# A change to a kernel

A Trainium2 kernel in raw Bass. Each change is traced through the code before it is run; then its result is given, and at the end why.

## The inputs

From the reference program:

~~~python
D_MODEL = 1024
BATCH = 1
SEQ = 256
DEPTH = 2
GRID_W = 64
CTX_LEN = 256
D_FF = 2816
MIX_W = D_MODEL
A_W = MIX_W // 2
B_W = MIX_W - A_W
GMLP_GROUPS = 4
GMLP_CH = A_W // GMLP_GROUPS
GMLP_CHUNK = 128
HGRN_HEADS = 4
HGRN_K = B_W // HGRN_HEADS
HGRN_V = B_W // HGRN_HEADS
HGRN_CHUNK = 64
IN_W = 2 * A_W + 5 * B_W
N_MOD = 9
EPS = 1e-6
POS_THETA = 10000.0
_first_inputs = first_inputs
_narrow_inputs = first_inputs
HEAD_DIM = 128
BLOCK = 128
NEG_INF = -1e30
RET_HEADS = D_MODEL // 256
RET_DK = 128
RET_DV = 256
RET_CHUNK = 128
RET_THETA = 10000.0
SWA_HEADS = D_MODEL // HEAD_DIM
SWA_KV_HEADS = 2
WINDOW = 128
T5_BUCKETS = 32
T5_MAX_DIST = 128
AX_HEADS = D_MODEL // HEAD_DIM
AX_KV_HEADS = 2
AX_THETA = 10000.0
D_FF_2 = 4 * D_MODEL
N_EVEN = (DEPTH + 1) // 2
N_ODD = DEPTH // 2
RET_Q = RET_HEADS * RET_DK
RET_V = RET_HEADS * RET_DV
SWA_Q = SWA_HEADS * HEAD_DIM
SWA_KV = SWA_KV_HEADS * HEAD_DIM
EVEN_IN = 2 * RET_Q + 2 * RET_V + SWA_Q + 2 * SWA_KV
def setup_inputs(seed=0):
    out = dict(first_inputs(seed))
    for name, value in second_inputs(seed + 1).items():
        if name != "x":
            out[name + "_2"] = value
    return out
def setup_inputs(seed=0):
    import zlib
    import numpy as np
    out = dict(_drawn_inputs(seed))
    spreads = {}
    factors = {'norm_mix_2': 3.181,
     'ret_norm_2': 8.0,
     'swa_q_norm_2': 8.0,
     'swa_k_norm_2': 8.0,
     'swa_sink_2': 8.0,
     't5_table_2': 4.087,
     'ax_q_norm_2': 8.0,
     'ax_k_norm_2': 8.0,
     'norm_mlp_2': 3.478}
    for name, (base, spread) in spreads.items():
        noise = np.random.default_rng([zlib.crc32(name.encode()), seed]).standard_normal(out[name].shape)
        drawn = base * np.exp(spread * noise) if base else spread * noise
        out[name] = __import__('jax').numpy.asarray(drawn.astype(out[name].dtype))
    for name, factor in factors.items():
        out[name] = (out[name] * factor).astype(out[name].dtype)
    return out
~~~

## The kernel

This version passes the check below. Parts that the changes do not touch are left out, as marked.

~~~python
from contextlib import ExitStack
import numpy as np
import concourse.bass as bass
from concourse import mybir
from concourse.alu_op_type import AluOpType as ALU
F32 = mybir.dt.float32
F32R = mybir.dt.float32r
U8 = mybir.dt.uint8
ACT = mybir.ActivationFunctionType
AXX = mybir.AxisListType.X
P = 128
D = 1024
KB = D // P
NL = 256
# ... lines 15 to 17 left out
SLOT = KB * 256
EPS = 1e-6
NEG = -1.0e30
TINY = 1.0e-19
LEVELS = 7
# ... lines 23 to 33 stand in the diff
    _at += _n
PRM_N = _at
def plan_slots():
    plan, slot, unit, ada = [], 0, 0, ADA_START
    def phase(kind, slots, units, rate=0, **more):
        nonlocal slot, unit, ada
        plan.append(dict(kind=kind, slot=slot, slots=slots, unit=unit, units=units, ada=ada, rate=rate, **more))
        slot += slots
        unit += units
        ada += min(rate * slots, ADA_UNITS - ada)
    norm = 0
    def do_norm(**more):
        nonlocal norm
        plan.append(dict(kind="norm", index=norm, slot=slot, unit=unit, ada=ada, **more))
        norm += 1
    def ffn(l, which, rate, tokens):
        do_norm(gain=("g_ffn1", "g_ffn2")[which], layer=l, mods=(0 + 6 * which, 1 + 6 * which), tokens=tokens,
                first=(l == 0 and which == 0))
        for t, nb in enumerate(THIRDS):
            if l + which == 0 and t:
                plan.append(dict(kind=("", "setup_loads", "setup")[t]))
            phase("ffn_up", nb, nb, rate, tokens=tokens, blocks=nb, layer=l, third=t)
            if t == 0:
                plan.append(dict(kind="gate", layer=l, mod=2 + 6 * which, half=True, ada=ada))
            phase("down", 4, 4, rate, tokens=tokens, kin=nb, gate=2 + 6 * which, layer=l, per=1, first=(t == 0))
    for l in range(2):
        both, lat = 512, (512 if l == 0 else 256)
# ... lines 61 to 63 left out
        plan.append(dict(kind="mixer", layer=l, unit=unit))
        plan.append(dict(kind="gate", layer=l, mod=5, half=False, ada=ada))
# ... lines 66 to 72 left out
        plan.append(dict(kind="even" if l == 0 else "odd", slot=slot, unit=unit))
# ... lines 74 to 78 left out
    for this, after in zip(plan, plan[1:] + [dict(kind=None)]):
# ... lines 80 to 137 left out
class Tally:
    def __init__(self, eng):
        self.eng, self.n, self.squares = eng, {}, 0
    def at(self, sem):
        return self.n.get(id(sem), 0)
    def skip(self, sem, by=1):
        self.n[id(sem)] = self.at(sem) + by
    def take(self, sem, by=1):
        self.skip(sem, by)
        self.eng.wait_ge(sem, self.at(sem))
def build(nc, T):
    ctx = ExitStack()
    with ctx:
        base = [nc.sbuf_base + (-nc.sbuf_base) % 64]
        def place(name, shape, dt=F32, at=None):
            size = int(np.prod(shape[1:])) * (1 if dt == U8 else 4)
            if at is None:
                at = base[0]
                base[0] += size + (-size) % 32
                assert base[0] <= nc.sbuf_usable_end, (name, base[0])
            return nc.alloc_sbuf_tensor_at(name, shape, dt, offset=at)
        def room(nbytes):
            at = base[0]
            base[0] += nbytes
            assert base[0] <= nc.sbuf_usable_end, base[0]
            return at
        def sem(name):
            return ctx.enter_context(nc.semaphore(name))
        X = place("X", [P, KB, 512])
        aH, aG, aZ, aT = room(32768), room(32768), room(57344), room(8192)
        HH = place("HH", [P, KB, 512], F32R, aH)
        HL = place("HL", [P, KB, 512], F32R, aH + 16384)
        GH = place("GH", [P, KB, 512], F32R, aG)
        GL = place("GL", [P, KB, 512], F32R, aG + 16384)
# ... lines 172 to 191 stand in the diff
        BS = place("BS", [P, 4, P])
# ... lines 193 to 196 left out
        LG = place("LG", [P, 3, 8])
# ... lines 198 to 204 stand in the diff
        BREL = place("BREL", [8, 512], F32, aZ + 15424)
        Ztm = place("Ztm", [P, 4, 4, 512], F32, aZ)
        Zfm = place("Zfm", [P, 3, 4, 512], F32, aZ + 32768)
        assert 32768 + 24576 == 57344
        V, I = Ztm[:, 0], Ztm[:, 3]
        KK = Ztm[:, 1:3]
        U, Q, OG = Zfm[:, 0], Zfm[:, 1], Zfm[:, 2]
        LF = [place("LF0", [P, 4, 512], F32, aZ), place("LF1", [P, 4, 512], F32, aZ + 32768)]
        GHI = place("GHI", [P, 2, 4, 512], F32R, aH)
        GLO = place("GLO", [P, 2, 4, 512], F32R, aH + 16384)
        E = [place("E0", [P, 8, P], F32, aZ), place("E1", [P, 8, P], F32, aZ + 4096)]
        KF = place("KF", [P, 2, 4, P], F32, aZ + 32768)
        KS = place("KS", [P, 4, P], F32, aZ + 32768 + 4096)
        KE = [place("KE0", [P, 4, P], F32, aZ + 32768 + 4096), place("KE1", [P, 4, P], F32, aZ + 32768 + 6144)]
        DIAG = place("DIAG", [P, 4, 512], F32, aZ)
        T8 = place("T8", [P, 4, 512], F32, aT)
# ... lines 221 to 227 stand in the diff
        VA = Z2[:, 8:16, :].rearrange("p (b c) t -> p b (c t)", b=2)
        DK = place("DK", [P, 4, 512], F32, aZ + 36864)
        TB = place("TB", [P, HEADS, 384], F32, aZ + 36864 + 8192)
# ... lines 231 to 237 left out
        TAB = place("TAB", [P, 2048], F32, aM)
# ... lines 239 to 245 stand in the diff
        w_landed = [sem("w_landed0"), sem("w_landed1")]
# ... lines 247 to 254 stand in the diff
        t5_ready, brel_mm, brel_ready = sem("t5_ready"), sem("brel_mm"), sem("brel_ready")
        bias_stored, bias_landed = sem("bias_stored"), sem("bias_landed")
        x_ready = sem("x_ready")
        sq_ready, sq_used = sem("sq_ready"), sem("sq_used")
        var_ready, std_ready = sem("var_ready"), sem("std_ready")
        t_ready, hh_ready, h_ready = sem("t_ready"), sem("hh_ready"), sem("h_ready")
        gh_ready, gl_ready = sem("gh_ready"), sem("gl_ready")
        dve_chain, act_chain = sem("dve_chain"), sem("act_chain")
        dve_to_act, act_to_dve = sem("dve_to_act"), sem("act_to_dve")
        dve_to_pe, act_to_pe = sem("dve_to_pe"), sem("act_to_pe")
        pe_to_dve, pe_to_act = sem("pe_to_dve"), sem("pe_to_act")
        ws_landed, lb_landed, tab_landed = sem("ws_landed"), sem("lb_landed"), sem("tab_landed")
        bc_landed, out_done = sem("bc_landed"), sem("out_done")
        arg_ready, exp_ready = sem("arg_ready"), sem("exp_ready")
        lr_ready, lr_used = sem("lr_ready"), sem("lr_used")
        ps_ready, kt_ready, kf_ready = sem("ps_ready"), sem("kt_ready"), sem("kf_ready")
        o_ready, o_read = sem("o_ready"), sem("o_read")
        ke_ready, u_ready, state_ready = sem("ke_ready"), sem("u_ready"), sem("state_ready")
        mods_read = sem("mods_read")
        gate_made, gate_read = sem("gate_made"), sem("gate_read")
# ... lines 275 to 287 left out
        def cols(ap, m):
# ... lines 289 to 301 stand in the diff
            if ph["kind"] == "in_even":
                return 2 if 4 <= i < 8 or i == 17 else 0
            return 2 if ph["kind"] == "in_odd" and i == 5 else 0
        CHAIN = [(0, 2, 3, False), (1, 3, 2, False), (0, 3, 0, True), (1, 2, 1, True), (0, 0, 1, True), (1, 1, 0, True)]
# ... lines 306 to 318 stand in the diff
            first_ada(1)
            sp.dma_start(X[:, :, NL:2 * NL], T["ctx"].rearrange("(k p) t -> p k t", p=P)).then_inc(x_landed, 16)
            for i in range(2, 7):
# ... lines 322 to 329 stand in the diff
                sp.dma_start(HOT[:], T["c_hot"]).then_inc(hot_landed, 16)
                sp.dma_start(T5[0:32, :], T["t5"]).then_inc(hot_landed, 16)
                stage(0)
            def stage(l):
                sp.dma_start(WS[:], T["ws"][l]).then_inc(ws_landed, 16)
                sp.dma_start(BS[:], T["bs"][l].partition_broadcast(P).rearrange("p (g t) -> p g t", g=4))\
                    .then_inc(ws_landed, 16)
            def tables(ph):
                for p in range(2):
# ... lines 339 to 344 stand in the diff
            def bounds(ph):
                sp.wait_ge(mm_done, ph["slot"])
# ... lines 347 to 356 stand in the diff
                if "slots" in ph:
                    def body(it, ph=ph, first=False):
                        for j in range(2):
                            slot = it * 2 + (ph["slot"] + j)
                            if not first:
                                sp.wait_ge(lo_ready, slot * 2 + 2)
                                weight_load(slot, j)
                            if ph["kind"] == "in_even" and it == 2 and j == 0:
# ... lines 365 to 372 stand in the diff
                if ph["kind"] == "gate" and ph["layer"] == 0 and ph["mod"] == 8:
                    sp.wait_ge(gate_made, 1)
                    stage(1)
            sp.wait_ge(bank_read[0], END_UNIT + BANK_CREDIT)
            sp.wait_ge(bank_read[1], END_UNIT + BANK_CREDIT)
            sp.dma_start(T["out"].rearrange("(k p) t -> p k t", p=P), X[:, :, 0:NL]).then_inc(out_done, 16)
            sp.wait_ge(out_done, 16)
        @block.tensor
        def _(pe):
# ... lines 382 to 385 left out
                return pe.matmul(out, a_lo, b_hi, start=False, stop=stop)
# ... lines 387 to 402 stand in the diff
                    if each is not None:
# ... lines 404 to 423 left out
            def column_sums(out, start=True, stop=True, N=512):
                n.take(sq_ready)
                buf = S2[:, n.squares % 2, 0:N]
                n.squares += 1
                pe.matmul(out, ones, buf, start=start, stop=stop).then_inc(sq_used, 1)
            def norm(ph):
                N = ph["tokens"]
                early = 0 if ph["first"] or ph.get("after_final") else 6
                if ph["first"]:
                    first_rows(0)
                for kb in range(early, KB):
# ... lines 435 to 447 stand in the diff
            def weights_phase(ph, normed, before):
                kind, N = ph["kind"], ph["tokens"]
                hbase = n.at(h_ready)
                loop = kind not in ("w_in", "in_even", "in_odd")
# ... lines 452 to 454 left out
                g_step = 2 if before in ("even", "odd") else 1
                gbase = n.at(gl_ready) - g_blocks // g_step
# ... lines 457 to 459 left out
                def body(it):
                    for j in range(2):
# ... lines 462 to 473 left out
                            mm = fm_slot(slot, j, j, N, lambda kb: HH[:, kb, 0:N], lambda kb: HL[:, kb, 0:N], each=each)
# ... lines 475 to 481 stand in the diff
                    for v in range(2):
# ... lines 483 to 494 left out
                if kind == "ffn_up":
                    n.skip(gl_ready, ph["blocks"])
                if kind == "mlp_up":
                    n.skip(gl_ready, 16)
# ... lines 499 to 501 left out
            def spatial_gate(ph, i):
# ... lines 503 to 507 left out
                for g in ((0, 1, 2) if i == 4 else (3,)):
# ... lines 509 to 513 left out
                    mm.then_inc(pe_to_dve, 1)
            def mixer(ph):
# ... lines 516 to 607 left out
                for h in range(4):
                    n.take(sq_ready)
                    buf = S2[:, n.squares % 2, :]
                    n.squares += 1
                    for tb in range(tbs):
                        at = 2 * (tbs * h + tb)
                        mm = pe.matmul(bank(0)[:, at:at + 2], buf[:, P * tb:P * tb + P], ones[:, 0:2], start=True, stop=True)
                    mm.then_inc(sq_used, 1)
                for h in range(4):
                    n.take(dve_to_pe)
                    pe.matmul(bank(1 + h)[:, 0:N], ones, DIAG[:, h, 0:N], start=True, stop=True).then_inc(pe_to_dve, 1)
                n.skip(gl_ready, 8)
            def rotate(mat, blocks):
                for i in range(blocks // 2):
# ... lines 622 to 627 stand in the diff
                    for s in range(2):
                        mm = pe.matmul(bank(4 + h)[:, NL * s:NL * s + NL], Z2[:, 4 + h, P * s:P * s + P], Z2[:, h, :],
                                       start=True, stop=True)
                    mm.then_inc(pe_to_dve, 1)
                for h in range(4):
                    n.take(dve_to_pe)
# ... lines 634 to 645 left out
                n.skip(gl_ready, 4)
            def attention(ph):
# ... lines 648 to 650 left out
                for i in range(4):
                    n.take(sq_ready)
                    buf = S2[:, n.squares % 2, :]
# ... lines 654 to 662 left out
                for h in range(HEADS):
# ... lines 664 to 666 left out
                    if h % 4 == 3:
                        mm.then_inc(pe_to_dve, 1)
                for h in range(HEADS):
                    if h % 4 == 0:
                        n.take(dve_to_pe)
                    if h >= 4:
                        n.take(kf_ready)
                    for jb in range(2):
                        for b in range(2):
                            mm = pe.transpose(bank(h % 4)[:, NL * jb + P * b:NL * jb + P * b + P],
                                              SB_[:, h, b, P * jb:P * jb + P], ident)
# ... lines 678 to 686 left out
                n.skip(gl_ready, 4)
# ... lines 688 to 715 stand in the diff
                    norm(ph)
# ... lines 717 to 727 left out
                elif kind == "setup":
# ... lines 729 to 735 stand in the diff
                    if normed:
                        n.skip(h_ready, KB)
        @block.scalar
        def _(act):
# ... lines 740 to 754 left out
            def square(dst_n, src):
                if n.squares >= 2:
                    act.wait_ge(sq_used, n.squares - 1)
                act.activation(S2[:, n.squares % 2, 0:dst_n], src, ACT.Square).then_inc(sq_ready, 1)
# ... lines 759 to 762 left out
            def norm(ph):
                N = ph["tokens"]
# ... lines 765 to 787 left out
            def ffn_up(ph):
                N = ph["tokens"]
                u0 = ph["unit"] + BANK_CREDIT
                def body(it):
                    after_slot(ph, it, 0, 2)
                    act.wait_ge(bank_read[1], it * 2 + u0)
                    for m in range(2):
                        act.activation(S2[:, m, 0:N], bank(m)[:, 0:N], ACT.Silu).then_inc(bank_read[0], 1)
# ... lines 796 to 800 left out
            def mlp_up(ph):
                before = n.at(dve_to_act)
                def body(it):
                    for j in range(2):
                        after_slot(ph, it, j, 2)
                        c = slice(256 * j, 256 * j + 256)
                        for m in range(2):
                            act.wait_ge(dve_to_act, it * 4 + (before + 2 * j + m - 3))
                            act.activation(S2[:, m, c], bank(2 * j + m)[:, 0:NL], ACT.Relu).then_inc(bank_read[j], 1)
                        for m in range(2):
                            act.wait_ge(dve_to_act, it * 4 + (before + 1 + 2 * j + m))
# ... lines 812 to 830 left out
            def w_in(ph):
# ... lines 832 to 958 left out
            def attention(ph):
# ... lines 960 to 972 left out
                for half in range(2):
                    n.take(dve_to_act)
                    if even:
                        c = slice(8 * half, 8 * half + 8)
                        act.activation(SM[:, 2, c], SM[:, 2, c], ACT.Exp)
                    for i in range(8 * half, 8 * half + 8):
# ... lines 979 to 994 left out
            def setup(ph):
                act.wait_ge(sums_landed, 16)
                act.activation(MC[:], SUMS[:, 0:2048].rearrange("p (d v t) -> p d v t", d=2, v=8), ACT.Copy)
                act.activation(MEND[:], SUMS[:, 2048:2304].rearrange("p (d t) -> p d t", d=2), ACT.Copy)
# ... lines 999 to 1007 stand in the diff
                if ph["kind"] in handlers:
# ... lines 1009 to 1015 left out
        def _(dve):
# ... lines 1017 to 1020 left out
            def split_lo(slot, j):
                for h in range(2):
                    dve.wait_ge(hi_ready, slot * 2 + (h + 1))
                    dve.tensor_tensor(WL[:, j, 4 * h:4 * h + 4, :], RAW[:, j, 4 * h:4 * h + 4, :],
                                      WH[:, j, 4 * h:4 * h + 4, :].bitcast(F32), ALU.subtract).then_inc(lo_ready, 1)
            def after_slot(ph, it, s, body_slots):
                slot0 = ph["slot"] + s
# ... lines 1028 to 1041 stand in the diff
                    link(dve.tensor_scalar(MODS[:, ph["mod"]], MODS[:, ph["mod"]], 0.5, None, ALU.mult))
                dve.engine_nop().then_inc(mods_read, 1)
                n.skip(mods_read)
            def inverse_rms(src, dst, width, signal, ready):
                dve.tensor_scalar(dst, src, 1.0 / width, EPS, ALU.mult, ALU.add).then_inc(signal, 1)
                n.take(ready)
                link(dve.reciprocal(dst, dst))
            def norm(ph):
# ... lines 1050 to 1056 stand in the diff
                    dve.tensor_tensor(MT[:], v, b, ALU.add).then_inc(mods_read, 1)
                    n.take(mods_read)
                    g = PRM[ph["gain"]] + KB * l
                    link(dve.scalar_tensor_tensor(MODS[:, mods[1]], MT[:], 1.0, cols(PR[:, g:g + KB], 2), ALU.add, ALU.mult))
                if mods and not ph["first"]:
                    modulations()
# ... lines 1063 to 1075 stand in the diff
                    for kb in range(KB):
                        ins = dve.scalar_tensor_tensor(X[:, kb, 0:N], X[:, kb, 0:N], PR[:, g + kb:g + kb + 1],
# ... lines 1078 to 1081 left out
                hbase = n.at(h_ready)
                dve.wait_ge(gl_ready, n.at(gl_ready))
                if hbase:
                    dve.wait_ge(h_ready, hbase)
                def scaled(kb):
                    if kb >= 2:
                        dve.wait_ge(h_ready, hbase + kb - 1)
                    for s, t in streams(N):
                        if mods:
                            a = MODS[:, mods[1], kb, s:s + 1]
                        else:
                            g = PRM[ph["gain"]] + KB * l + kb
                            a = PR[:, g:g + 1]
# ... lines 1095 to 1110 left out
                n.skip(h_ready, KB)
# ... lines 1112 to 1118 left out
            def ffn_up(ph):
                N = ph["tokens"]
# ... lines 1121 to 1126 stand in the diff
                    for m in range(2):
                        dve.wait_ge(bank_read[0], it * 2 + (u0 + m + 1))
# ... lines 1129 to 1135 left out
                n.skip(gh_ready, ph["slots"])
                n.skip(gl_ready, ph["slots"])
            def mlp_up(ph):
                u0, g0, l0 = ph["unit"] + BANK_CREDIT, n.at(gh_ready), n.at(gl_ready)
# ... lines 1140 to 1152 left out
                n.skip(gh_ready, 2 * ph["slots"])
                n.skip(gl_ready, 2 * ph["slots"])
            def down(ph):
                N, per = ph["tokens"], ph["per"]
                def body(it):
# ... lines 1158 to 1163 stand in the diff
                                x = blk(X, it * 4 + (2 * v + m), t)
                                if ph["gate"] is None:
                                    ins = dve.tensor_tensor(x, bank(2 * v + m)[:, t], x, ALU.add)
                                else:
                                    a = MODS[:, ph["gate"], bass.ds(it * 4 + (2 * v + m), 1), s:s + 1]\
# ... lines 1169 to 1171 left out
                repeat(dve, 2, body, ph is not PLAN[-1])
            def splits_only(ph):
# ... lines 1174 to 1179 stand in the diff
                    dve.wait_ge(bank_read[p], ph["unit"] + BANK_CREDIT)
            def prepare(ph, i):
                l, N = ph["layer"], ph["tokens"]
                tbs = N // P
                if i == 2:
# ... lines 1185 to 1191 left out
                    dve.tensor_tensor(v3, v3, cols(vs, P), ALU.mult).then_inc(dve_to_pe, 1)
                if i in (5, 6):
# ... lines 1194 to 1196 left out
                    for g in ((0, 1) if i == 5 else (2, 3)):
                        n.take(pe_to_dve)
                        t = T2[:, g % 2, 0:N]
                        gg = PRM["g_gmlp"] + 4 * l + g
                        link(dve.scalar_tensor_tensor(t.rearrange("p (b t) -> p b t", b=tbs),
                                                      bank(4 + g % 3)[:, 0:N].rearrange("p (b t) -> p b t", b=tbs),
                                                      PR[:, gg:gg + 1], bc(BS[:, g, :], tbs), ALU.mult, ALU.add))
# ... lines 1204 to 1256 left out
            def mixer(ph):
# ... lines 1258 to 1261 left out
                for d in range(2):
                    n.take(act_to_dve)
                    rest(GLO[:, d], LF[d][:], GHI[:, d]).then_inc(dve_to_pe, 1)
# ... lines 1265 to 1325 left out
                def k_copy(used):
# ... lines 1327 to 1329 left out
                    if used:
                        dve.wait_ge(lr_used, n.at(lr_used) + 2)
# ... lines 1332 to 1337 left out
                dve.wait_ge(lr_used, n.at(lr_used) + 2)
# ... lines 1339 to 1346 left out
                for h in range(4):
                    dve.tensor_tensor(DIAG[:, h, 0:N].rearrange("p (b t) -> p b t", b=tbs), bc(ident, tbs),
                                      cols(VS[:, tbs * h:tbs * h + tbs], P), ALU.mult).then_inc(dve_to_pe, 1)
                def head(h):
                    n.take(pe_to_dve)
                    if h >= 2:
                        dve.wait_ge(gl_ready, n.at(gl_ready))
                    t = T2[:, h % 2, 0:N]
                    gg = PRM["g_hgrn"] + 4 * l + h
                    link(dve.scalar_tensor_tensor(t, Q[:, h, 0:N], PR[:, gg:gg + 1], bank(1 + h)[:, 0:N], ALU.mult, ALU.mult))
                    dve.tensor_tensor(t, t, OG[:, h, 0:N], ALU.mult).then_inc(dve_to_act, 1)
                def lower(h):
                    n.take(gh_ready)
                    rest(GL[:, 4 + h, 0:N], T2[:, h % 2, 0:N], GH[:, 4 + h, 0:N]).then_inc(gl_ready, 1)
                    n.skip(gl_ready)
# ... lines 1362 to 1366 left out
                dve.wait_ge(gl_ready, n.at(gl_ready))
            def rope(blocks, rot, c, s):
                n.take(pe_to_dve)
                z = Z2[:, 0:blocks, :]
                dve.tensor_tensor(rot[:], PSA[:, 0:blocks // 2, :].rearrange("p a (b t) -> p (a b) t", b=2),
                                  bc(TAB[:, s:s + NL], blocks), ALU.mult)
# ... lines 1373 to 1379 stand in the diff
                    link(dve.tensor_scalar(DK[:, h, :], TAB[:, 1024:1536], LG[:, 2, h:h + 1], None, ALU.mult))
# ... lines 1381 to 1385 left out
                for h in range(4):
                    n.take(pe_to_dve)
                    dve.scalar_tensor_tensor(RP[:, h, :], bank(4 + h), float(P) ** -0.5, DK[:, h, :], ALU.mult, ALU.mult)\
                        .then_inc(dve_to_pe, 1)
# ... lines 1390 to 1392 left out
                sums = PSA[:, 4:6, :].rearrange("p a t -> p (a t)")
                dve.tensor_scalar(rrs, sums, 1.0 / (2 * P), EPS, ALU.mult, ALU.add).then_inc(dve_to_act, 1)
                n.skip(act_to_dve)
            def finish_retention():
                rrs = RRS[:].rearrange("p h t -> p (h t)")
                link(dve.reciprocal(rrs, rrs))
                for b in range(KB):
                    g = PRM["g_ret"] + b
                    ins = dve.scalar_tensor_tensor(RY[:, b, :], RY[:, b, :], PR[:, g:g + 1], RRS[:, b // 2, :],
# ... lines 1402 to 1411 left out
            def attention(ph):
# ... lines 1413 to 1425 left out
                dve.engine_nop().then_inc(dve_to_pe, 1)
# ... lines 1427 to 1456 left out
                for half in range(2):
# ... lines 1458 to 1462 left out
                    dve.tensor_tensor(s16[:, c, :], s16[:, c, :], cols(SM[:, 4, c], NL), ALU.mult).then_inc(dve_to_pe, 1)
# ... lines 1464 to 1490 left out
def kernel(**inputs):
# ... lines 1492 to 1519 left out
    for l in range(2):
        stream += ffn(a["ffn1_w1"][l], a["ffn1_w3"][l], a["ffn1_w2"][l])
        w = a["w_in"][l]
# ... lines 1523 to 1527 left out
    for l in range(2):
# ... lines 1529 to 1532 left out
        for h in range(2):
            stream += whole(a["w_mlp_up_2"][l][:, 2 * D * h:2 * D * h + 2 * D])
# ... lines 1535 to 1552 stand in the diff
        "decay": a["ret_decay_logit_2"].reshape(8), "sink": a["swa_sink_2"].reshape(8), "t5": a["t5_table_2"],
        **shape_constants(),
    }
    arrays = {f"in_{k}": np.ascontiguousarray(v) for k, v in arrays.items()}
    nc = bacc.Bacc("TRN2", target_bir_lowering=False, num_devices=1, dynamic_dma_scratch_size=1024)
    T = {k[3:]: nc.dram_tensor(k, v.shape, mybir.dt.from_np(v.dtype), kind="ExternalInput").ap() for k, v in arrays.items()}
    T["out"] = nc.dram_tensor("out_0", (D, NL), F32, kind="ExternalOutput").ap()
    build(nc, T)
    r = run_bass_kernel_spmd(nc, [arrays], core_ids=[0])
    return r.results[0]["out_0"].T.reshape(1, NL, D)
~~~

## The check

Each version is built for the chip and then run in the instruction-level simulator with its race detector on. The run must end, and the outputs must be finite and agree with the reference within bounds. A version can fail by a data race, a semaphore race, a deadlock, NaN or inf, wrong values, a read of memory that it has not written, or a refusal by the build. The simulator fills memory that was never written with NaN and refuses most reads of bytes that still belong to an earlier tile.

## Change 1, to the kernel above

~~~diff
--- before.py
+++ after.py
@@ -23,11 +23,12 @@
 ADA_START = 16
 ADA_PER_LAYER = 72
 ADA_UNITS = 2 * ADA_PER_LAYER
+ADA_HELD = 128
 MLPB = 32
 HEADS = 8
 PRM = {}
 _at = 0
-for _name, _n in (("cond", 16), ("b_ada", 144), ("g_ffn1", 16), ("g_mix", 16), ("g_ffn2", 16), ("g_final", 8),
+for _name, _n in (("sel", 2), ("b_ada", 144), ("g_ffn1", 16), ("g_mix", 16), ("g_ffn2", 16), ("g_final", 8),
                   ("g_mix2", 16), ("g_mlp2", 16), ("g_gmlp", 8), ("g_hgrn", 8), ("g_ret", 8),
                   ("g_swa", 2), ("g_ax", 2)):
     PRM[_name] = _at
@@ -172,20 +173,20 @@
         RAW = place("RAW", [P, 2, KB, 256])
         WH = place("WH", [P, 2, KB, 256], F32R)
         WL = place("WL", [P, 2, KB, 256], F32R)
-        ADA = place("ADA", [P, 2, KB, P])
+        ADA = place("ADA", [P, KB, 256])
         RSTD = place("RSTD", [P, 512])
         S2 = place("S2", [P, 2, 512], F32, aT)
         T2 = place("T2", [P, 2, 512], F32, aT + 4096)
-        ROWS = place("ROWS", [2, 2, 512], F32, aT + 4096)
         POS = place("POS", [P, 4 * 68], F32, aT)
         aM = room(9216)
         MC = place("MC", [P, 2, 8, P], F32R, aM)
         MEND = place("MEND", [P, 2, P], F32R, aM + 8192)
         MASK = place("MASK", [P, 8, P], U8)
-        SMALL = place("SMALL", [P, 4, P])
+        aSmall = room(2048)
+        SMALL = place("SMALL", [P, 4, P], F32, aSmall)
         ident, ones, rot_ret, rot_ax = (SMALL[:, i, :] for i in range(4))
         PR = place("PR", [P, PRM_N])
-        SC = place("SC", [P, KB, 2])
+        SC = place("SC", [P, KB, 32], F32, aSmall + 1024)
         MODS = place("MODS", [P, 9, KB, 2])
         MT = place("MT", [P, KB, 2])
         WS = place("WS", [P, 4, P])
@@ -198,7 +199,7 @@
         SM = place("SM", [P, 5, 16])
         QS = place("QS", [P, 16])
         GAIN = place("GAIN", [P, 1])
-        Zada = place("Zada", [P, 14, KB, P], F32, aZ)
+        Zada = place("Zada", [P, 7, KB, 256], F32, aZ)
         SUMS = place("SUMS", [P, 26 * P], F32, aZ)
         HOT = place("HOT", [33, 512], F32, aZ + 13312)
         T5 = place("T5", [33, 8], F32, aZ + 15360)
@@ -221,7 +222,9 @@
         PS = place("PS", [P, 4, P], F32, aZ + 32768 + 6144)
         LK = place("LK", [P, LEVELS, P], F32, aT)
         RQ = place("RQ", [P, LEVELS, P], F32, aT + 3584)
-        QHAT = place("QHAT", [P, 2, 2, P])
+        aQhat = room(2048)
+        QHAT = place("QHAT", [P, 2, 2, P], F32, aQhat)
+        ROWS = place("ROWS", [P, 2, 256], F32, aQhat)
         STATE = [place("ST0", [P, 4, 4, P], F32, aG + 8192), place("ST1", [P, 4, 4, P], F32, aG + 16384 + 8192)]
         LB = [place("LBA", [P, 2, 2, 512], F32, aG + 8192), place("LBB", [P, 2, 2, 512], F32, aG + 16384 + 8192)]
         Z2 = place("Z2", [P, 36, NL], F32, aZ)
@@ -239,7 +242,8 @@
         G2H = GH[:, :, :].rearrange("p a (b t) -> p (a b) t", b=2)
         G2L = GL[:, :, :].rearrange("p a (b t) -> p (a b) t", b=2)
         PSA = ctx.enter_context(nc.psum_tensor("PSA", [P, 8, 512], F32))
-        MODP = PSA[:, 7, 0:2 * ADA_UNITS]
+        MODP = PSA[:, 7, 0:2 * ADA_HELD]
+        ADAR = PSA[:, 7, 256:512]
         def bank(i):
             return PSA[:, i, :]
         scratch = nc.dram_tensor("scratch_bias", (HEADS, P * 513), F32, kind="Internal")
@@ -247,8 +251,8 @@
         hi_ready, lo_ready = sem("hi_ready"), sem("lo_ready")
         mm_done = sem("mm_done")
         bank_read = [sem("bank_read0"), sem("bank_read1")]
-        ada_landed = [sem("ada_landed0"), sem("ada_landed1")]
-        zada_landed, ada_done = [sem(f"zada_landed{i}") for i in range(7)], sem("ada_done")
+        ada_landed, zada_landed = sem("ada_landed"), [sem(f"zada_landed{i}") for i in range(7)]
+        ada_used, rows_copied, ada_done = sem("ada_used"), sem("rows_copied"), sem("ada_done")
         par_landed, sums_landed, x_landed = sem("par_landed"), sem("sums_landed"), sem("x_landed")
         hot_landed = sem("hot_landed")
         cond_ready = sem("cond_ready")
@@ -289,13 +293,10 @@
             return ap.unsqueeze(2).to_broadcast([P, ap.shape[-1], m])
         def blk(ap3, i, sl):
             return ap3[:, bass.ds(i, 1), sl].rearrange("p a f -> p (a f)")
-        def ada_count(ph, it):
-            return 0 if ph["kind"] == "w_in" and ph["ada"] + 2 * it + 1 >= ADA_UNITS else ph["rate"]
-        def ada_at(ph, it, j, k):
-            return it * (2 * ph["rate"]) + (ph["ada"] + j * ph["rate"] + k)
-        def ada_turn(ph, j, k):
-            u = ph["ada"] + j * ph["rate"] + k
-            return u % 2, (u - 14) // 2
+        def has_ada(ph, it):
+            return bool(ph["rate"]) and not (ph["kind"] == "w_in" and ph["ada"] + 2 * it + 1 >= ADA_UNITS)
+        def ada_group(ph, it):
+            return it + ph["ada"] // 2
         def token_major(ph, i):
             if ph["kind"] == "w_in":
                 return {0: 4 if ph["layer"] == 0 else 2, 2: 4, 3: 4, 4: 4}.get(i // 2, 0)
@@ -306,13 +307,13 @@
         @block.sync
         def _(sp):
             sp.dma_start(PR[:], T["params"]).then_inc(par_landed, 16)
-            sp.dma_start(SMALL[:], T["c_small"].rearrange("p (a f) -> p a f", a=4)).then_inc(par_landed, 16)
+            sp.dma_start(SMALL[:, 0:2], T["c_small"][:, 0:2 * P].rearrange("p (a f) -> p a f", a=2)).then_inc(par_landed, 16)
+            sp.dma_start(SC[:], T["cond"].rearrange("p (k s) -> p k s", k=KB)).then_inc(par_landed, 16)
             def weight_load(slot, j):
                 sp.dma_start(RAW[:, j], T["weights"][bass.ds(slot, 1)].rearrange("u p f -> p (u f)")
                              .rearrange("p (k c) -> p k c", k=KB)).then_inc(w_landed[j], 16)
             def first_ada(i):
-                sp.dma_start(Zada[:, 2 * i:2 * i + 2], T["w_ada"][2 * i:2 * i + 2].rearrange("u p f -> p u f")
-                             .rearrange("p u (k c) -> p u k c", k=KB)).then_inc(zada_landed[i], 16)
+                sp.dma_start(Zada[:, i], T["w_ada"][i].rearrange("p (k c) -> p k c", k=KB)).then_inc(zada_landed[i], 16)
             first_ada(0)
             sp.dma_start(POS[:], T["c_pos"]).then_inc(x_landed, 16)
             sp.dma_start(X[:, :, 0:NL], T["x"].rearrange("(k p) t -> p k t", p=P)).then_inc(x_landed, 16)
@@ -322,8 +323,7 @@
                 first_ada(i)
                 if i > 4:
                     weight_load(i - 5, i - 5)
-            for u in (14, 15):
-                sp.dma_start(ADA[:, u % 2], T["w_ada"][u].rearrange("p (k c) -> p k c", k=KB)).then_inc(ada_landed[u % 2], 16)
+            sp.dma_start(ADA[:], T["w_ada"][7].rearrange("p (k c) -> p k c", k=KB)).then_inc(ada_landed, 16)
             def setup_loads():
                 sp.wait_ge(t5_ready, 1)
                 sp.dma_start(SUMS[:], T["c_sums"]).then_inc(sums_landed, 16)
@@ -339,6 +339,7 @@
                     sp.wait_ge(bank_read[p], ph["unit"] + BANK_CREDIT)
                 sp.wait_ge(bias_stored, 16)
                 sp.dma_start(TAB[:], T["c_tables"]).then_inc(tab_landed, 16)
+                sp.dma_start(SMALL[:, 2:4], T["c_small"][:, 2 * P:4 * P].rearrange("p (a f) -> p a f", a=2)).then_inc(tab_landed, 16)
                 sp.dma_start(TB[:], bass.AP(scratch, 127, [[512, P], [513 * P, HEADS], [1, 384]])).then_inc(bias_landed, 16)
                 sp.dma_start(SINK8[:], T["sink"].partition_broadcast(P)).then_inc(bc_landed, 16)
                 sp.dma_start(LG[:, 0, :], T["decay"].partition_broadcast(P)).then_inc(bc_landed, 16)
@@ -347,10 +348,10 @@
                 for d in range(2):
                     for r in range(2):
                         sp.dma_start(LB[0][:, d, r, :], T["lb"][d, r].partition_broadcast(P)).then_inc(lb_landed, 16)
-            def ada_load(u, buf):
-                sp.wait_ge(ada_done, u - 1)
-                sp.dma_start(ADA[:, buf], T["w_ada"][bass.ds(u, 1)].rearrange("u p f -> p (u f)")
-                             .rearrange("p (k c) -> p k c", k=KB)).then_inc(ada_landed[buf], 16)
+            def ada_load(g):
+                sp.wait_ge(ada_used, g)
+                sp.dma_start(ADA[:], T["w_ada"][bass.ds(g, 1)].rearrange("u p f -> p (u f)")
+                             .rearrange("p (k c) -> p k c", k=KB)).then_inc(ada_landed, 16)
             for ph in PLAN:
                 if ph["kind"] == "setup_loads":
                     setup_loads()
@@ -365,8 +366,8 @@
                                 tables(ph)
                             if ph["kind"] == "w_in" and ph["layer"] == 1 and it == 1 and j == 1:
                                 bounds(ph)
-                            for k in range(ada_count(ph, it)):
-                                ada_load(ada_at(ph, it, j, k), ada_turn(ph, j, k)[0])
+                        if has_ada(ph, it):
+                            ada_load(ada_group(ph, it))
                     if ph["slot"] == 0:
                         body(0, first=True)
                     repeat(sp, ph["slots"] // 2, body, loop=ph["kind"] not in ("w_in", "in_even"), first=int(ph["slot"] == 0))
@@ -387,16 +388,23 @@
             def slot_half(slot, kb):
                 if kb % 4 == 0:
                     pe.wait_ge(lo_ready, slot * 2 + (LO_CREDIT + 1 + kb // 4))
-            def ada_unit(u, buf, src):
+            def ada_rows(out, src):
                 for kb in range(KB):
-                    mm = pe.matmul(MODP[:, bass.ds(u * 2, 2)], src[:, buf, kb, :], SC[:, kb, :],
-                                   start=(kb == 0), stop=(kb == KB - 1))
+                    q = kb % 4
+                    mm = pe.matmul(out[32 * q:32 * q + 32, :], SC[:, kb, :], src[:, kb, :], start=(kb < 4), stop=(kb >= 4))
+                mm.then_inc(ada_used, 1)
+            def ada_columns(col, buf):
+                for c in range(2):
+                    mm = pe.matmul(MODP[:, bass.ds(col + 2 * c, 2)], ROWS[:, buf, P * c:P * c + P], sel,
+                                   start=True, stop=True)
                 mm.then_inc(ada_done, 1)
-            def ada_units(ph, it, j):
-                for k in range(ada_count(ph, it)):
-                    buf, before = ada_turn(ph, j, k)
-                    pe.wait_ge(ada_landed[buf], it * (16 * ph["rate"]) + 16 * (before + 1))
-                    ada_unit(ada_at(ph, it, j, k), buf, ADA)
+            def ada_turn(ph, it):
+                pe.wait_ge(mods_read, n.at(mods_read))
+                pe.wait_ge(ada_landed, it * 16 + 16 * (ph["ada"] // 2 - 6))
+                ada_rows(ADAR, ADA)
+            def ada_finish(ph, it):
+                pe.wait_ge(rows_copied, it + (ph["ada"] // 2 + 1))
+                ada_columns(it * 4 + 2 * (ph["ada"] % ADA_HELD), 0)
             def fm_slot(slot, par, j, N, src_hi, src_lo, nk=KB, start=True, stop=True, each=None):
                 for kb in range(nk):
                     slot_half(slot, kb)
@@ -435,13 +443,11 @@
                     column_sums(bank(4)[:, 0:N], kb == 0, kb == KB - 1, N)
                 if ph.get("mods"):
                     if ph["first"]:
-                        first_rows(1)
-                        for g in range(2, 4):
-                            first_columns(g - 2)
+                        for g in range(1, 8):
                             first_rows(g)
-                        first_columns(2)
-                        first_columns(3)
-                    n.take(mods_read)
+                            first_columns(g - 1)
+                        first_columns(7)
+                    n.skip(mods_read)
             def unit_sums(ph, u):
                 for kb in (2 * u, 2 * u + 1):
                     column_sums(bank(4)[:, 0:ph["tokens"]], kb == 0, False, ph["tokens"])
@@ -475,7 +481,8 @@
                         mm.then_inc(mm_done, 1)
                         if ph["squares"] and 2 * it + j:
                             unit_sums(ph, 2 * it + j - 1)
-                        ada_units(ph, it, j)
+                        if has_ada(ph, it):
+                            (ada_finish if j else ada_turn)(ph, it)
                         if kind == "w_in":
                             spatial_gate(ph, jj)
                 def body_of_two_slot_units(it):
@@ -622,6 +629,7 @@
                     mm = pe.matmul(bank(i), mat, Z2[:, 2 * i:2 * i + 2, :], start=True, stop=True)
                 mm.then_inc(pe_to_dve, 1)
             def retention(ph):
+                pe.wait_ge(tab_landed, 32)
                 rotate(rot_ret, 8)
                 n.take(dve_to_pe)
                 for h in range(4):
@@ -688,28 +696,19 @@
             def first_rows(g):
                 if g == 0:
                     pe.wait_ge(cond_ready, 1)
-                out = bank(5 + g % 2)[0:2, :]
-                for half in range(2):
-                    u = 4 * g + 2 * half
-                    if u < 14:
-                        pe.wait_ge(zada_landed[u // 2], 16)
-                        src = Zada[:, u:u + 2]
-                    else:
-                        for b in range(2):
-                            pe.wait_ge(ada_landed[b], 16)
-                        src = ADA[:, 0:2]
-                    for kb in range(KB):
-                        mm = pe.matmul(out[:, 256 * half:256 * half + 256], SC[:, kb, :], src[:, :, kb, :],
-                                       start=(kb == 0), stop=(kb == KB - 1))
-                mm.then_inc(pe_to_dve, 1)
+                if g >= 2:
+                    pe.wait_ge(rows_copied, g - 1)
+                if g < 7:
+                    pe.wait_ge(zada_landed[g], 16)
+                else:
+                    pe.wait_ge(ada_landed, 16)
+                ada_rows(bank(5 + g % 2)[:, 0:256], Zada[:, g] if g < 7 else ADA)
             def first_columns(g):
-                n.take(dve_to_pe)
-                for c in range(4):
-                    u = 4 * g + c
-                    pe.matmul(MODP[:, 2 * u:2 * u + 2], ROWS[:, g % 2, P * c:P * c + P], ident[0:2, 0:2],
-                              start=True, stop=True).then_inc(ada_done, 1)
+                pe.wait_ge(rows_copied, g + 1)
+                ada_columns(4 * g, g % 2)
             n.skip(gl_ready, GL_CREDIT)
-            pe.wait_ge(par_landed, 32)
+            sel = PR[:, PRM["sel"]:PRM["sel"] + 2]
+            pe.wait_ge(par_landed, 48)
             for i, ph in enumerate(PLAN):
                 kind = ph["kind"]
                 if kind == "norm":
@@ -729,7 +728,7 @@
                     pe.wait_ge(hot_landed, 32)
                     pe.matmul(bank(4)[0:8, :], T5[:], HOT[:], start=True, stop=True).then_inc(brel_mm, 1)
                 elif kind == "gate":
-                    n.take(mods_read)
+                    n.skip(mods_read)
                 else:
                     normed = PLAN[i - 1]["kind"] == "norm"
                     weights_phase(ph, normed, PLAN[i - 2 if PLAN[i - 1]["kind"] == "gate" else i - 1]["kind"])
@@ -999,9 +998,8 @@
                 act.wait_ge(brel_ready, 1)
                 act.dma_start(scratch.ap().rearrange("h (r x) -> h r x", r=P)[:, :, 0:512],
                               BREL[:].unsqueeze(1).to_broadcast([HEADS, P, 512])).then_inc(bias_stored, 16)
-            act.wait_ge(par_landed, 32)
-            act.activation(SC[:], PR[:, PRM["cond"]:PRM["cond"] + 16].rearrange("p (k s) -> p k s", k=KB), ACT.Silu)\
-                .then_inc(cond_ready, 1)
+            act.wait_ge(par_landed, 48)
+            act.activation(SC[:], SC[:], ACT.Silu).then_inc(cond_ready, 1)
             handlers = {"norm": norm, "ffn_up": ffn_up, "mlp_up": mlp_up, "down": down, "w_in": w_in, "in_even": in_proj,
                         "in_odd": in_proj, "mixer": mixer, "setup": setup}
             for ph in PLAN:
@@ -1028,14 +1026,20 @@
                 if ph is PLAN[-1] and slot0 + body_slots * it + 2 >= SLOTS:
                     return
                 split_lo(it * body_slots + (slot0 + 2), slot0 % 2)
+            def rows_copy(ph, it):
+                if has_ada(ph, it):
+                    g = ada_group(ph, it)
+                    dve.wait_ge(ada_used, g + 1)
+                    dve.tensor_copy(ROWS[:, 0, :], ADAR).then_inc(rows_copied, 1)
             def rest(out, value, hi):
                 return dve.tensor_tensor(out, value, hi.bitcast(F32), ALU.subtract)
             def modulation(l, mod):
                 u = ADA_PER_LAYER * l + KB * mod
-                return (MODP[:, 2 * u:2 * u + 2 * KB].rearrange("p (k s) -> p k s", k=KB),
+                held = u % ADA_HELD
+                return (MODP[:, 2 * held:2 * held + 2 * KB].rearrange("p (k s) -> p k s", k=KB),
                         cols(PR[:, PRM["b_ada"] + u:PRM["b_ada"] + u + KB], 2))
             def gate(ph):
-                dve.wait_ge(ada_done, ph["ada"])
+                dve.wait_ge(ada_done, ph["ada"] // 2)
                 v, b = modulation(ph["layer"], ph["mod"])
                 link(dve.tensor_tensor(MODS[:, ph["mod"]], v, b, ALU.add))
                 if ph["half"]:
@@ -1050,7 +1054,7 @@
                 N, l = ph["tokens"], ph.get("layer", 0)
                 mods = ph.get("mods")
                 def modulations():
-                    dve.wait_ge(ada_done, ph["ada"])
+                    dve.wait_ge(ada_done, ph["ada"] // 2)
                     v, b = modulation(l, mods[0])
                     dve.tensor_tensor(MODS[:, mods[0]], v, b, ALU.add)
                     v, b = modulation(l, mods[1])
@@ -1063,13 +1067,13 @@
                 n.take(sq_used, KB)
                 inverse_rms(bank(4)[:, 0:N], RSTD[:, 0:N], D, var_ready, std_ready)
                 if ph["first"]:
-                    for g in range(4):
-                        n.take(pe_to_dve)
+                    for g in range(8):
+                        dve.wait_ge(ada_used, g + 1)
                         if g >= 2:
-                            dve.wait_ge(ada_done, 4 * (g - 1))
-                        dve.tensor_copy(ROWS[:, g % 2, :], bank(5 + g % 2)[0:2, :]).then_inc(dve_to_pe, 1)
-                        if g < 2:
-                            split_lo(g, g)
+                            dve.wait_ge(ada_done, g - 1)
+                        dve.tensor_copy(ROWS[:, g % 2, :], bank(5 + g % 2)[:, 0:256]).then_inc(rows_copied, 1)
+                        if g in (3, 7):
+                            split_lo(g // 4, g // 4)
                     modulations()
                 if ph.get("final"):
                     g = PRM["g_final"]
@@ -1121,6 +1125,7 @@
                 u0, g0, l0 = ph["unit"] + BANK_CREDIT, n.at(gh_ready), n.at(gl_ready)
                 def body(it):
                     after_slot(ph, it, 0, 2)
+                    rows_copy(ph, it)
                     after_slot(ph, it, 1, 2)
                     dve.wait_ge(gl_ready, it * 2 + l0)
                     dve.wait_ge(mm_done, it * 2 + (ph["slot"] + 2))
@@ -1158,6 +1163,8 @@
                     for v in range(2):
                         for s in range(per):
                             after_slot(ph, it, per * v + s, 2 * per)
+                        if v == 0:
+                            rows_copy(ph, it)
                         dve.wait_ge(mm_done, it * (2 * per) + (ph["slot"] + per * v + per))
                         for m in range(2):
                             for s, t in streams(N):
@@ -1174,6 +1181,8 @@
                 for i in range(ph["slots"]):
                     after_slot(ph, i // 2, i % 2, 2)
                     if ph["kind"] == "w_in":
+                        if i % 2 == 0:
+                            rows_copy(ph, i // 2)
                         prepare(ph, i)
             def read_out(ph):
                 for p in range(2):
@@ -1373,7 +1382,7 @@
                 link(dve.tensor_tensor(z, z, bc(TAB[:, c:c + NL], blocks), ALU.mult))
                 dve.tensor_tensor(z, z, rot[:], ALU.add).then_inc(dve_to_pe, 1)
             def retention(ph):
-                dve.wait_ge(tab_landed, 16)
+                dve.wait_ge(tab_landed, 32)
                 n.take(act_to_dve)
                 link(dve.scalar_tensor_tensor(LG[:, 2, :], LG[:, 0, :], 0.0, LG[:, 1, :], ALU.min, ALU.subtract))
                 for h in range(4):
@@ -1535,18 +1544,20 @@
             stream += deep(a["w_mlp_down_2"][l][2 * D * h:2 * D * h + 2 * D])
     weights = np.concatenate(stream)
     assert weights.shape[0] == SLOTS
-    w_ada = a["w_ada"].reshape(2, KB, P, ADA_PER_LAYER, P).transpose(0, 3, 2, 1, 4).reshape(ADA_UNITS, P, KB * P)
+    w_ada = a["w_ada"].reshape(2, KB, P, ADA_PER_LAYER // 2, 256).transpose(0, 3, 2, 1, 4).reshape(ADA_UNITS // 2, P, SLOT)
     def feat(v):
         return v.reshape(-1, P).T
-    cond = np.stack([a["c"][0], a["c_ctx"]], axis=1).reshape(KB, P, 2).transpose(1, 0, 2).reshape(P, 16)
+    cond = np.zeros((P, KB, 32), np.float32)
+    cond[:, :, 0:2] = np.stack([a["c"][0], a["c_ctx"]], axis=1).reshape(KB, P, 2).transpose(1, 0, 2)
+    sel = (np.arange(P)[:, None] % 32 == np.arange(2)).astype(np.float32)
     params = np.concatenate(
-        [cond, feat(a["b_ada"]), feat(a["norm_ffn1_g"]), feat(a["norm_mix_g"]), feat(a["norm_ffn2_g"]),
+        [sel, feat(a["b_ada"]), feat(a["norm_ffn1_g"]), feat(a["norm_mix_g"]), feat(a["norm_ffn2_g"]),
          feat(a["norm_final_g"]), feat(a["norm_mix_2"]), feat(a["norm_mlp_2"]), feat(a["gmlp_norm_g"]),
          feat(a["hgrn_norm_g"]), feat(a["ret_norm_2"]), feat(a["swa_q_norm_2"]), feat(a["swa_k_norm_2"]),
          feat(a["ax_q_norm_2"]), feat(a["ax_k_norm_2"])], axis=1)
     assert params.shape == (P, PRM_N)
     arrays = {
-        "weights": weights, "w_ada": w_ada, "params": params,
+        "weights": weights, "w_ada": w_ada, "params": params, "cond": cond.reshape(P, KB * 32),
         "x": a["x"][0].T, "ctx": a["ctx"][0].T,
         "ws": a["gmlp_ws"].transpose(0, 3, 1, 2), "bs": a["gmlp_bs"].reshape(2, 512),
         "lb": np.stack([a["hgrn_lb_fwd"], a["hgrn_lb_bwd"]]),
~~~

### Trace

1. The diff, hunk by hunk.
- Constants: `ADA_HELD = 128`; `("sel", 2)` replaces `("cond", 16)` in PR.
- Placement: ADA `[P, KB, 256]`; SC `[P, KB, 32]` at `aSmall + 1024`; ROWS `[P, 2, 256]` on QHAT's bytes; Zada `[P, 7, KB, 256]`.
- Bank 7: MODP is columns 0 to 255, ADAR columns 256 to 511.
- Semaphores: one `ada_landed`; new `ada_used`, `rows_copied`.
- Helpers: `has_ada`, `ada_group`.
- SP: SMALL in two halves, SC load, 256-column ada loads, `ada_load(g)`.
- PE: `ada_rows`, `ada_columns`, `ada_turn`, `ada_finish`; mods_read takes become skips; retention waits `tab_landed` 32.
- ACT: in-place Silu on SC, `par_landed` 48.
- DVE: `rows_copy`, held indices, `ada_done` targets halved, eight first groups.
- Host: w_ada regrouped, cond padded, sel built.

2. Sizes. ADA is 8·256·4 = 8192 bytes, as 2·8·128·4 was. Zada is 7·8·256·4 = 57344, exactly aZ. SC is 8·32·4 = 1024, filling SMALL slots 2 and 3. ROWS is 2·256·4 = 2048, equal to QHAT. PR loses 56 bytes and the separate SC goes away, so space shrinks.

3. Host layout. `reshape(2, KB, P, 36, 256).transpose(0, 3, 2, 1, 4)` gives [2, 36, P, KB, 256], then (72, P, 2048), and SLOT is 2048. Group g holds units 2g and 2g+1. cond is zero in columns 2 to 31, and Silu(0) is 0. sel is [128, 2], one where p % 32 equals s.

4. `ada_rows` arithmetic. kb 0 to 3 start quadrants 0 to 3; kb 4 to 7 add to the same quadrants. Does a `start=True` in quadrant 1 clear quadrant 0's bits? The Trainium skill's PSUM page makes the zero region one bank by the written quadrants, so quadrant 0 keeps its bits. MODP data in bank 7 survives because only bits are cleared, and nothing accumulates onto MODP. Outputs start at 0, 32, 64 or 96 with 32 stationary columns, legal column tiles. All 128 rows are written, those past each pair as zeros. `ada_columns` multiplies ROWS (128 by 128) by sel and sums the four quadrants: column 4g+2c is unit 2g+c. Correct.

5. First norm. PE issues rows(0), the column sums, then for g = 1 to 7 rows(g), columns(g-1), and last columns(7). rows(2) reuses bank 5 and waits `rows_copied` 1. DVE g=0 waits `ada_used` 1; g=2 waits `ada_done` 1, meaning columns(0) has read ROWS[0]. columns(1) waits `rows_copied` 2. At g=7 PE waits `rows_copied` 6 and `ada_landed` 16; DVE waits `ada_used` 8 and `ada_done` 6. columns(7) waits 8, then `ada_done` is 8, matching `ph["ada"] // 2` = 8. No cycle. split_lo moves to g=3 and g=7; PE needs neither slot until after these groups.

6. Streaming groups. First phase ada=16: SP group 8 waits `ada_used` 8, so ADA is consumed. PE waits `ada_landed` 16·(8-6) = 32, meaning groups 7 and 8. DVE waits `ada_used` 9, copies, making `rows_copied` 9; ada_finish waits 0+8+1 = 9 and writes column 32 = 4·8. At it=1: SP 9, PE 48, DVE 10, finish 10, column 36. Only one ADA load is in flight at a time, so each landed wait is met by one set of increments.

7. Can the load order deadlock? SP's trip `it` issues weight loads 2it and 2it+1 first, then ada_load, waiting for PE's trip it-1, j=0. That PE work uses earlier weights and the earlier ADA load. DVE's after_slot before rows_copy in trip it-1 needs slot 2it, issued ahead of ada_load(it). In down, rows_copy stands after v=0's split, and PE posts `ada_used` before j=1. In w_in, the copy precedes prepare(i), and PE slot i needs bank reads from earlier slots. No cycle is visible.

8. Plan counts. One group per two slots requires rate 1. Rates are in lines left out; counts agree: 22 up plus 12 down is 34 slots, w_in is 3584/256 = 14. With w_out carrying no ada: 16, 50, 64, 98, 132. Last w_in: it=5 gives 132+11 = 143, included; it=6 gives 145, excluded; six groups reach 144. Does a phase straddle 128, spilling MODP columns into ADAR? From 98, the final ffn_up ends at 98+22+8 = 128 for any order of thirds, and the last down begins at held column 0. The w_out rate is not printed; this total is consistent with it being zero.

9. Wrap. Layer 1 mod 7 is unit 128, held 0; mod 8 is 136, held 8. Slices of 8 units do not cross the edge. The columns they replace were layer 0 mods 0 and 1, read in the first norm.

10. Bank 7 after the takes became skips. `ada_turn` waits `mods_read` at its current total before writing ADAR. DVE posts the norm's increment on the second MODP read and the gate's on its following nop after the link. During the ADAR copy PE's next bank-7 write is ada_finish, behind `rows_copied`. Later bank-7 writes in retention come after many PE waits on `lo_ready` from later DVE work. Closed.

11. ROWS against QHAT. A ROWS copy after the mixer waits an `ada_used` that PE posts after its mixer reads. The reverse case is, in each layer, w_in's last ada_finish against the QHAT write; that write is in omitted lines, though the mixer's earlier PE stages stand between.

12. SC against rot_ret and rot_ax. Tables run in in_even, after all ada groups, behind bank_read of prior phases, and PE then waits `tab_landed` 32. DVE also waits 32. ACT's and PE's printed `par_landed` waits are both 48; DVE's first PR read follows `sq_used` from PE.

13. ROWS reuse in streaming. The copy of group g waits ada_rows(g), which PE completes after columns(g-1). The Trainium skill's tensor page has matmuls completing in program order, so the copy cannot overtake the read.

14. The riskiest new access is ADAR in the bank of MODP; `pe.wait_ge(mods_read, n.at(mods_read))` and the `rows_copied` wait close it. Residual doubt lies with omitted rates and QHAT's writer. The forecast is a pass.

Verdict before the run: it passes the check (chance of passing: 82 in 100).

### Result

The version failed with a data race.

~~~text
PsumBankConflict: PSUM bank conflict (core 0): DVE READ(PSA) and the earlier PE WRITE(PSA) both use PSUM bank 1, partitions 0-31, and nothing orders them: the earlier instruction is PE instruction #3437 and engine DVE is only synchronized with PE instructions through #3422.
Prior Instruction I-4668 :  PE Matmult out=[dt.float32@PSA_set+512:[[4096, 128], [1, 512]]] in=[dt.float32r@GH_52_set+512:[[4096, 128], [1, 512]], dt.float32r@WL_56_set+384:[[4096, 128], [1, 128]]] start_tensor_calc=False stop_tensor_calc=False tile_size=(128, 128) tile_position=(0, 0) 
Current Instruction I-18768 : DVE TensorScalarPtr wait:S[pe_to_dve]>=5 out=[dt.float32@T2_60_set:[[1024, 128], [1, 512]]] in=[dt.float32@Zfm_86_set+2048:[[6144, 128], [1, 512]], dt.float32@PR_66_set+242:[[262, 128], [1, 1]], dt.float32@PSA_set+512:[[4096, 128], [1, 512]]] op0=AluOpType.mult reverse0=False op1=AluOpType.mult reverse1=False apply_transpose=False is_tensor_scalar_addr=False is_scalar_tensor_tensor=True is_tensor_tensor_scan=False negate_second_output=False  update:S[dve_chain]++1
~~~

## Trying a fix

The DVE instruction is `head(0)` of layer 0's mixer: it reads `bank(1 + h)` at `PSA_set+512`, Q at `Zfm_86_set+2048` and `g_hgrn` at `PR_66_set+242`, after `pe_to_dve` 5, the first DIAG product. The PE write, #3437, multiplies `GH_52_set+512` by `WL_56_set+384`: block 1 of the projection after the mixer. DVE is synchronized only through #3422. The GMLP blocks of GH are likely ready early, so no data wait holds that projection until the heads have read banks 1 to 4. PE's `n.take(mods_read)` at the gate with `mod=5` did: DVE posts it after its mixer. The change's `n.skip(mods_read)` dropped it, and `ada_turn` guards ADAR only. The repair must order PE behind the heads. Other gates follow `ffn_up`, whose banks `bank_read` covers; the norm's skip is followed by h_ready.

~~~diff
--- before.py
+++ after.py
@@ -729,5 +729,8 @@
                     pe.matmul(bank(4)[0:8, :], T5[:], HOT[:], start=True, stop=True).then_inc(brel_mm, 1)
                 elif kind == "gate":
-                    n.skip(mods_read)
+                    if ph["mod"] == 5:
+                        n.take(mods_read)
+                    else:
+                        n.skip(mods_read)
                 else:
                     normed = PLAN[i - 1]["kind"] == "norm"
~~~

DVE posts this `mods_read` from the gate's nop, after every head has read its bank, so PE cannot start the projection early in either layer. The count is unchanged, since take and skip both add one. DVE's gate needs only `ada_done` increments that PE posted before its mixer, so no cycle arises. No space is added. The remaining risk is a later fault that this one hid, such as an unprinted access relying on another skipped wait, or QHAT sharing in layer 1. Chance of passing: 85 in 100.

The patched version passed the check.

The pass confirms that ordering PE behind the gate after the mixer cures the race; the patched version was not run on a chip. At this gate the patch takes back the skip; the other skips stay. A `gl_ready` wait at PE's mixer end is another place, which was not tried. "`ada_turn` guards ADAR only" is too narrow: `ada_finish` follows it, so it covers MODP's columns too. What `bank_read` and `h_ready` hold on PE rests partly on left-out waits.

## Why change 1 failed

The deciding rule is that a wait on a semaphore that VectorE increments in its own order, on an engine instruction such as the gate's `engine_nop`, also orders the reads and writes that VectorE completed before that increment, whatever the semaphore is named for. `skip` only adds to the count and gives no order. Before the change, the take at this gate kept PE's next bank writes behind all four heads.

A chip is harmed: the Trainium skill's PSUM page says that a TensorE write meeting a VectorE read in one bank and quadrant raises `PSUM_COLLISION`, and the read mostly gets wrong data. PE could also overwrite the value before it is read.

The trace in hindsight. Step 10 went wrong. It treated "Bank 7 after the takes became skips" as the whole question and ended "Closed." It assumed that the wait on `mods_read` protected only the mods in bank 7.

The wait moved into `ada_turn` cannot stand in for the take: it is called after a slot's matmuls, and only where `has_ada` holds.

Three printed places showed the gap: the plan's mixer followed by a gate, `bank(1 + h)[:, 0:N]` in `head`, and the removed take between them. `down` reading `bank(2 * v + m)` shows projections using the same low banks.

Step 11 looked at the mixer only for ROWS and QHAT, and step 14 ranked ADAR as the riskiest access without listing what else the removed take had ordered. The patched version keeps the ADAR scheme, which steps 4 to 6 worked out.

To carry over. When a semaphore take becomes a count-only skip, list every buffer and PSUM bank the signalling engine touched before that increment, at each plan position where the take ran. Then find another wait for each before the waiting engine's next access that conflicts with it, or keep the take.
